# A change to a kernel

A Trainium2 kernel in raw Bass. Each change is traced through the code before it is run; then its result is given, and at the end why.

## The inputs

From the reference program:

~~~python
D_MODEL = 1024
BATCH = 1
SEQ = 256
DEPTH = 2
CHUNK = 64
N_A_LAYERS = DEPTH // 2
N_B_LAYERS = DEPTH - N_A_LAYERS
N_DENSE_LAYERS = (DEPTH + 1) // 2
N_MOE_LAYERS = DEPTH // 2
A_HEADS = 8
A_HEAD_DIM = D_MODEL // A_HEADS
A_WIDTH = A_HEADS * A_HEAD_DIM
A_CONV = 4
A_IN_COLS = 4 * A_WIDTH + 2 * A_HEADS
B_Q_HEADS = 16
B_KV_HEADS = 4
B_HEAD_DIM = 64
B_GROUP = B_Q_HEADS // B_KV_HEADS
WINDOW = 128
WINDOW_CHUNKS = WINDOW // CHUNK
BAND = (WINDOW_CHUNKS + 1) * CHUNK
REL_BUCKETS = 32
REL_MAX_DIST = 128
D_FF = 2816
N_EXPERTS = 8
TOP_K = 2
D_FF_EXPERT = 3584
MOE_BLOCK = 256
EPS = 1e-6
kernel_name = "hybrid_yoco_deltanet_swa_sink_moe"
_drawn_inputs = setup_inputs
def setup_inputs(seed: int = 0) -> dict:
    key = jax.random.key(seed)
    ks = iter(jax.random.split(key, 32))
    f32 = jnp.float32
    def nrm(shape, scale):
        return jax.random.normal(next(ks), shape, f32) * scale
    def gain(shape):
        return 1.0 + nrm(shape, 0.02)
    dt = jnp.exp(jax.random.uniform(next(ks), (N_A_LAYERS, A_HEADS), f32,
                                    math.log(1e-3), math.log(1e-1)))
    return {
        "x": nrm((BATCH, SEQ, D_MODEL), 1.0),
        "attn_norm_w": gain((DEPTH, D_MODEL)),
        "ffn_norm_w": gain((DEPTH, D_MODEL)),
        "a_w_in": nrm((N_A_LAYERS, D_MODEL, A_IN_COLS), D_MODEL ** -0.5),
        "a_conv_w": nrm((N_A_LAYERS, A_CONV, 3 * A_WIDTH), A_CONV ** -0.5),
        "a_a_log": jnp.log(jax.random.uniform(next(ks), (N_A_LAYERS, A_HEADS), f32, 1.0, 16.0)),
        "a_dt_bias": dt + jnp.log(-jnp.expm1(-dt)),
        "a_onorm_w": gain((N_A_LAYERS, A_HEAD_DIM)),
        "a_w_out": nrm((N_A_LAYERS, A_WIDTH, D_MODEL), A_WIDTH ** -0.5),
        "kv_norm_w": gain((D_MODEL,)),
        "w_kv": nrm((D_MODEL, 2 * B_KV_HEADS * B_HEAD_DIM), D_MODEL ** -0.5),
        "b_w_q": nrm((N_B_LAYERS, D_MODEL, B_Q_HEADS * B_HEAD_DIM), D_MODEL ** -0.5),
        "b_sinks": nrm((N_B_LAYERS, B_Q_HEADS), 0.5),
        "b_w_o": nrm((N_B_LAYERS, B_Q_HEADS * B_HEAD_DIM, D_MODEL), (B_Q_HEADS * B_HEAD_DIM) ** -0.5),
        "rel_bias": nrm((REL_BUCKETS, B_Q_HEADS), 0.5),
        "ffn_w_gate": nrm((N_DENSE_LAYERS, D_MODEL, D_FF), D_MODEL ** -0.5),
        "ffn_w_up": nrm((N_DENSE_LAYERS, D_MODEL, D_FF), D_MODEL ** -0.5),
        "ffn_w_down": nrm((N_DENSE_LAYERS, D_FF, D_MODEL), D_FF ** -0.5),
        "moe_router": nrm((N_MOE_LAYERS, D_MODEL, N_EXPERTS), D_MODEL ** -0.5),
        "moe_w_gate": nrm((N_MOE_LAYERS, N_EXPERTS, D_MODEL, D_FF_EXPERT), D_MODEL ** -0.5),
        "moe_w_up": nrm((N_MOE_LAYERS, N_EXPERTS, D_MODEL, D_FF_EXPERT), D_MODEL ** -0.5),
        "moe_w_down": nrm((N_MOE_LAYERS, N_EXPERTS, D_FF_EXPERT, D_MODEL), D_FF_EXPERT ** -0.5),
        "final_norm_w": gain((D_MODEL,)),
    }
def setup_inputs(seed=0):
    import zlib
    import numpy as np
    out = dict(_drawn_inputs(seed))
    spreads = {}
    factors = {'kv_norm_w': 4.477, 'b_sinks': 40.213, 'final_norm_w': 7.971}
    for name, (base, spread) in spreads.items():
        noise = np.random.default_rng([zlib.crc32(name.encode()), seed]).standard_normal(out[name].shape)
        drawn = base * np.exp(spread * noise) if base else spread * noise
        out[name] = __import__('jax').numpy.asarray(drawn.astype(out[name].dtype))
    for name, factor in factors.items():
        out[name] = (out[name] * factor).astype(out[name].dtype)
    return out
~~~

## The kernel

This version passes the check below. Parts that the changes do not touch are left out, as marked.

~~~python
import math
from contextlib import ExitStack
import numpy as np
import concourse.bass as bass
from concourse import mybir
F32 = mybir.dt.float32
F32R = mybir.dt.float32r
I32 = mybir.dt.int32
U32 = mybir.dt.uint32
ALU = mybir.AluOpType
ACT = mybir.ActivationFunctionType
AX = mybir.AxisListType
P = 128
T, D = 256, 1024
NT, KT = T // P, D // P
C = 64
NC = T // C
H, DH = 8, 128
NU = NT * H
CONV = 4
QH, KVH, HD = 16, 4, 64
PAIRS = QH // 2
BAND = 3 * C
BUCKETS, MAX_DIST = 32, 128
RELS = BAND + C - 1
FF, FS = 2816, 256
# ... lines 27 to 32 stand in the diff
EPS = 1e-6
LEVELS = 6
def bucket_table():
    rel = np.arange(RELS) - (2 * C + C - 1)
    nb = BUCKETS // 2
    exact = nb // 2
    dist = np.abs(rel)
# ... lines 40 to 44 left out
def constants():
# ... lines 46 to 60 left out
    add("later", same & (r[:, None] > r[None, :]))
# ... lines 62 to 79 left out
class Chain:
    def __init__(self, eng, sem):
        self.eng, self.sem, self.base, self.n = eng, sem, 0, 0
    def __call__(self, ins):
        self.n += 1
        ins.then_inc(self.sem, 1)
# ... lines 86 to 92 left out
def trunk(nc, ins, consts, cat, out):
    ctx = ExitStack()
    with ctx:
        def sb(name, shape, dt=F32):
            return ctx.enter_context(nc.sbuf_tensor(name, shape, dt))
        def sem(name):
            return ctx.enter_context(nc.semaphore(name))
        slot0 = -(-nc.sbuf_base // 64) * 64
        slot_space = sb("slot_space", [P, 3 * KT * 512 + 16])
        slot = [nc.alloc_sbuf_tensor_at(f"weights{k}", [P, KT * 512], F32, offset=slot0 + 4 * k * KT * 512)
# ... lines 103 to 106 left out
        xt = nc.alloc_sbuf_tensor_at("xt", [P, KT, T], F32, offset=xt0)
# ... lines 108 to 111 left out
        cst = sb("cst", [P, consts.shape[1]])
# ... lines 113 to 124 left out
        qhi = [rounded(f"qkv_hi{k}", 4096, ws0 + 4 * o_) for k, o_ in enumerate((11776, 16896))]
        qlo = [rounded(f"qkv_lo{k}", 4096, slot0 + 4 * k * KT * 512) for k in range(3)]
        x0h = rounded("qkv_x_hi", KT * T, ws0 + 4 * 24064)
        x0l = rounded("qkv_x_lo", KT * T, xn0)
# ... lines 129 to 134 left out
        bank = [ctx.enter_context(nc.psum_tensor(f"bank{k}", [P, 512], F32)) for k in range(8)]
        bias_rows = nc.dram_tensor("bias_rows", (QH, RELS + 1), F32, kind="Internal")
        def K(name):
            o, n = cat[name]
            return cst[:, o:o + n]
        def view(t, off, *dims):
            n = 1
            for d in dims:
                n *= d
            v = t[:, off:off + n]
            if len(dims) == 2:
                return v.rearrange("p (a b) -> p a b", b=dims[1])
            if len(dims) == 3:
                return v.rearrange("p (a b c) -> p a b c", b=dims[1], c=dims[2])
            return v
# ... lines 150 to 153 left out
        g8 = [view(s, 0, KT, 512) for s in slot]
        d4 = [view(s, 0, 4, D) for s in slot]
        kq = view(ws, 0, 2, H, T)
        vT = view(ws, 4096, H, T)
        conv = view(ws, 6144, 2, T)
        sq = view(ws, 6656, 2, H, T)
# ... lines 160 to 168 left out
        lgtri = view(ws, 20992, NU, C)
# ... lines 170 to 172 left out
        dec = view(ws, 23040, NU, C)
# ... lines 174 to 199 left out
        cw = view(sm, 24, CONV * 24)
# ... lines 201 to 241 left out
        half = view(sm, 694, 2)
# ... lines 243 to 247 left out
        loaded = [sem(f"loaded{k}") for k in range(3)]
        s_ss, s_rstd, s_xn, s_tp = sem("s_ss"), sem("s_rstd"), sem("s_xn"), sem("s_tp")
        s_xta, s_xtv = sem("s_xta"), sem("s_xtv")
        s_xth, s_xtl = sem("s_xth"), sem("s_xtl")
        q_hi, q_lo, q_lop, s_x0h, s_x0l = (sem(n) for n in ("q_hi", "q_lo", "q_lop", "s_x0h", "s_x0l"))
        s_h = sem("s_h")
# ... lines 254 to 260 stand in the diff
        s_gc, s_eg = sem("s_gc"), sem("s_eg")
        s_sq, s_sumsq, s_ssq, s_rkq = sem("s_sq"), sem("s_sumsq"), sem("s_ssq"), sem("s_rkq")
        s_brk, s_bme, s_egq, s_xg = sem("s_brk"), sem("s_bme"), sem("s_egq"), sem("s_xg")
        s_cwin, s_tlin, s_cst2, s_bexp = sem("s_cwin"), sem("s_tlin"), sem("s_cst2"), sem("s_bexp")
        s_lgtri, s_decmm, s_dec, s_bmm = sem("s_lgtri"), sem("s_decmm"), sem("s_dec"), sem("s_bmm")
        s_dbeta, s_gram, s_U = sem("s_dbeta"), sem("s_gram"), sem("s_U")
# ... lines 267 to 294 left out
        w_in, conv_w = ins["a_w_in"], ins["a_conv_w"]
        NATIVE = {0: 0, 2: 1, 3: 2, 4: 3}
        first_gate = view(slot[1], KT * FS, KT, FS)
        class Mlp:
            def __init__(self, g, u, t, d, act, hid, hT, hTl, first, cols):
                self.g, self.u, self.t, self.d, self.act, self.hid, self.hT, self.hTl = g, u, t, d, act, hid, hT, hTl
                self.first, self.cols = first, cols
# ... lines 302 to 306 left out
        def cols(w, c0, n):
            return w[:, c0:c0 + n].rearrange("(k p) n -> p k n", p=P)
        @block.sync
        def _(sp):
            sp.dma_start(h[:, :, :], ins["x"][0].rearrange("(t p) d -> p t d", p=P)).then_inc(s_x, 16)
            def load(k, dst, src, free=None, count=0):
                if free is not None:
                    sp.wait_ge(free, count)
# ... lines 315 to 321 stand in the diff
                    load(c % 3, g8[c % 3], cols(w, c0, 512), s_proj, 4 * (c - 3) + 4)
                else:
                    load(c % 3, g8[c % 3], cols(w, c0, 512), s_gate_mm, 2)
            wg, wu, wd = ins["ffn_w_gate"][0], ins["ffn_w_up"][0], ins["ffn_w_down"][0]
            gf = [view(s, 0, KT, FS) for s in slot]
            df = view(slot[2], 0, 2, D)
# ... lines 328 to 341 left out
            load(0, g8[0], cols(ins["w_kv"], 0, 512), w_lo[0], 2 * NF)
            load(1, g8[1], cols(ins["b_w_q"][0], 0, 512), w_lo[1], 2 * NF)
            load(2, g8[2], cols(ins["b_w_q"][0], 512, 512), w_lo[2], 2 * NF)
            mg, mu, md = ins["moe_w_gate"][0], ins["moe_w_up"][0], ins["moe_w_down"][0]
            sp.wait_ge(f_g, NF)
            sp.dma_start(view(first_chunk, 0, KT, ES), cols(mg[0], 0, ES)).then_inc(s_first, 16)
            load(0, g8[0], cols(ins["b_w_o"][0], 0, 512), s_vmm2, 1)
            load(1, g8[1], cols(ins["b_w_o"][0], 512, 512), s_qmm, 2)
            load(2, d4[2], md[0][0:ES, :].rearrange("(k p) n -> p k n", p=P), s_qmm, 4)
            load(0, g8[0], cols(mg[0], ES, ES), s_aw, 3)
            load(1, g8[1], cols(mu[0], 0, ES), s_aw, 4)
            load(1, g8[1], cols(mu[0], ES, ES), w_lo[1], 2 * NF + 2)
            sp.wait_ge(s_items, 1)
            n_more = sp.value_load(n_item[0:1, 0:1], min_val=E - 1, max_val=ITEMS - 1)
            def e_load(i, e, e1, last):
                def gu(k, w, x, f, s):
                    load(k, g8[k], w[bass.ds(x, 1), :, bass.ds(f * ES, ES)].rearrange("e (k p) n -> p (e k) n", p=P),
# ... lines 359 to 367 left out
                if not last:
# ... lines 369 to 371 left out
                if not last:
# ... lines 373 to 388 left out
        def _(pool):
            link = Chain(pool, pch)
            pool.dma_start(alog, ins["a_a_log"][0:1, :].to_broadcast([P, H])).then_inc(s_small, 16)
            pool.dma_start(dtb, ins["a_dt_bias"][0:1, :].to_broadcast([P, H])).then_inc(s_small, 16)
            pool.dma_start(onrow, ins["a_onorm_w"][0:1, :].to_broadcast([P, DH])).then_inc(s_small, 16)
            pool.dma_start(sinkrow, ins["b_sinks"][0:1, :].to_broadcast([P, QH])).then_inc(s_small, 16)
            pool.dma_start(relb[0:BUCKETS, :], ins["rel_bias"]).then_inc(s_relb, 16)
            def rstd(dst, src, n, sem_out, inv):
                link(pool.tensor_scalar(src, src, inv, EPS, ALU.mult, ALU.add))
                pool.tensor_tensor(dst, src, n, ALU.pow).then_inc(sem_out, 1)
            half2 = K("minus_half")
            def norm_rstd(k):
                for t in range(NT):
                    pool.wait_ge(s_ss, 2 * k + t + 1)
                    rstd(rs[:, k, t:t + 1], ss[:, k, t:t + 1], half2[:, 0:1], s_rstd, 1.0 / D)
            pool.wait_ge(s_const, 16)
# ... lines 405 to 411 stand in the diff
            pool.wait_ge(s_ssq, 2)
            pool.tensor_tensor(rkq.rearrange("p a b -> p (a b)"), ssq.rearrange("p a b -> p (a b)"), half2,
                               ALU.pow).then_inc(s_rkq, 1)
            pool.wait_ge(s_brk, 1)
            pool.tensor_tensor(dbeta, many(K("eye64"), NU), wide(brk, C), ALU.mult).then_inc(s_dbeta, 1)
            pool.wait_ge(s_rkq, 1)
            pool.tensor_tensor(drq, many(K("eye64"), NU), wide(rkq[:, 1, :], C), ALU.mult).then_inc(s_dbeta, 1)
            pool.dma_start(router[:, :, :], ins["moe_router"][0].rearrange("(k p) n -> p k n", p=P)).then_inc(s_router, 16)
# ... lines 420 to 439 left out
        def _(act):
            link = Chain(act, ach)
            names = [ins["attn_norm_w"][0:1, :], ins["ffn_norm_w"][0:1, :], None,
                     ins["attn_norm_w"][1:2, :], ins["ffn_norm_w"][1:2, :], None]
            names[2] = ins["kv_norm_w"].rearrange("(a n) -> a n", a=1)
            names[5] = ins["final_norm_w"].rearrange("(a n) -> a n", a=1)
            def row_load(k):
                if k >= 2:
                    act.wait_ge(s_xn, 2 * (k - 2) + 2)
                act.dma_start(rows[k % 2][:, :], names[k].to_broadcast([P, D])).then_inc(s_row[k % 2], 16)
            def squares(k, h_done=None, base=0, tiles=range(NT)):
                for t in tiles:
                    if h_done is not None:
                        act.wait_ge(h_done, base + 2 * t + 2)
                    act.activation(xt_junk, h[:, t, :], ACT.Square, accum_out=ss[:, k, t:t + 1]).then_inc(s_ss, 1)
                    if t == 0:
                        act.wait_ge(s_ss, 2 * k + 1)
            def turned(k, groups=range(4)):
                if k not in NATIVE:
                    for g in groups:
                        t, q = divmod(g, 2)
                        act.wait_ge(s_tp, 4 * k + g + 1)
                        act.activation(view(xth, 0, KT, T)[:, 4 * q:4 * q + 4, t * P:(t + 1) * P],
                                       bank[6 + q][:, :].rearrange("p (a b) -> p a b", b=P),
                                       ACT.Copy).then_inc(s_xth, 1)
                    return
                for g in (0, 2):
                    act.wait_ge(s_tp, 4 * k + g + 1)
                    act.activation(xt[:, 0:4, (g // 2) * P:(g // 2 + 1) * P],
                                   bank[6][:, :].rearrange("p (a b) -> p a b", b=P), ACT.Copy).then_inc(s_xta, 1)
            xt_junk = view(ws, 0, D)
            n0 = cat["minus_half"][0] + cat["minus_half"][1]
            act.dma_start(cst[:, 0:n0], consts[:, 0:n0]).then_inc(s_const, 16)
            row_load(0)
            act.dma_start(convrow[0:96, :], conv_w[0].rearrange("j (t c) -> (j t) c", c=P)).then_inc(s_cwin, 16)
# ... lines 475 to 503 stand in the diff
            act.wait_ge(s_small, 16 * 4)
            act.activation(alog, alog, ACT.Exp).then_inc(s_soft, 1)
# ... lines 506 to 527 stand in the diff
                               bank[[4, 6][n % 2]][:, :], ACT.Silu).then_inc(s_gate, 1)
            for lv in range(1, LEVELS):
                for g in range(2):
                    n = 2 * lv + g
                    act.wait_ge(s_X, n + 1)
                    act.activation(xs[:, g * 8:(g + 1) * 8, :], bank[g][:, :].rearrange("p (a b) -> p a b", b=C),
                                   ACT.Copy).then_inc(s_xs, 1)
            for g in range(2):
                act.wait_ge(s_wmm, g + 1)
                for par in range(2):
                    act.activation(wT[:, 8 * g:8 * g + 8, par, :], bank[2 + par][:, :].rearrange("p (a b) -> p a b", b=C),
                                   ACT.Copy).then_inc(s_w, 1)
            for n in range(NC):
                t, par = divmod(n, 2)
                r = slice(par * C, par * C + C)
# ... lines 543 to 547 left out
                for hh in range(H):
                    un = t * H + hh
                    a = act.activation(o2[r, hh, :], bank[2 + hh // 4][r, (hh % 4) * DH:(hh % 4 + 1) * DH],
                                       ACT.Copy, scale=egq[r, un:un + 1])
                a.then_inc(s_o1, 1)
            for g in range(4):
                act.wait_ge(s_otp, g + 1)
                act.activation(xt[:, 4 * (g % 2):4 * (g % 2) + 4, (g // 2) * P:(g // 2 + 1) * P],
                               bank[(5, 7, 0, 1)[g]][:, :].rearrange("p (a b) -> p a b", b=P),
                               ACT.Copy).then_inc(s_ot, 1)
            def w_round(m, k, s, freed=None, count=0):
                n = m.cols // 2
                seen = {0: PRE[0], 1: PRE[1], 2: PRE[2]}[k] if m is ffn else PRE_M[k]
                act.wait_ge(loaded[k], s * 16 + 16 * (seen + 1))
                if freed is not None:
                    act.wait_ge(freed, count)
                for j in range(2):
                    act.activation(whi[k][:, j * n:(j + 1) * n], slot[k][:, j * n:(j + 1) * n],
                                   ACT.Copy).then_inc(w_hi[k], 1)
            w_round(ffn, 1, 0)
            act.wait_ge(s_first_f, 16)
            for j in range(2):
                act.activation(view(whi[0], 1024 * j, 4, FS), first_gate[:, 4 * j:4 * j + 4, :],
                               ACT.Copy).then_inc(w_hi[0], 1)
# ... lines 572 to 576 left out
            def silu(m, s, first=False):
# ... lines 578 to 580 left out
                act.activation(act_h, bank[0][:, :], ACT.Silu).then_inc(m.act, 1)
            def hid_round(m, s):
                act.wait_ge(m.t, s + 1)
                act.activation(hTh[:, :], bank[2][:, :], ACT.Copy).then_inc(m.hT, 1)
# ... lines 585 to 607 left out
            act.activation(kN.rearrange("p a b -> p (a b)"), bank[0][:, :], ACT.Copy).then_inc(s_kT, 1)
# ... lines 609 to 620 left out
            for g in range(4):
                act.wait_ge(s_qmm, g + 1)
                act.activation(qT2[:, 2 * g:2 * g + 2, :], bank[3 + g % 2][:, :].rearrange("p (a b) -> p a b", b=T),
                               ACT.Copy, scale=HD ** -0.5).then_inc(s_qT, 1)
# ... lines 625 to 630 left out
            for n in range(NC):
                for g in range(PAIRS // 2):
# ... lines 633 to 638 left out
                    src = bank[6 + m % 2][:, :].rearrange("p (a b) -> p a b", b=P)
                    dst = pT[m % 2]
                    if nk == 1 or w == P:
                        act.activation(dst[0:w, 0:2 * nk, :], src[0:w, 0:2 * nk, :], ACT.Copy).then_inc(s_pTc, 2)
                    else:
                        act.activation(dst[:, 0:2, :], src[:, 0:2, :], ACT.Copy).then_inc(s_pTc, 1)
                        act.activation(dst[0:w, 2:4, :], src[0:w, 2:4, :], ACT.Copy).then_inc(s_pTc, 1)
            act.wait_ge(s_first, 16)
            for j in range(2):
                w_ = slice(2048 * j, 2048 * j + 2048)
                act.activation(whi[0][:, w_], first_chunk[:, w_], ACT.Copy).then_inc(w_hi[0], 1)
# ... lines 650 to 654 left out
            def gathered(n):
                for q in range(2):
                    act.wait_ge(m_gath, n * 2 + (q + 1))
                    act.activation(xeh[:, q * 512:(q + 1) * 512], bank[5 + q][:, :], ACT.Copy).then_inc(m_X, 1)
            def turned_back(i):
                act.wait_ge(m_Pt, i + 1)
                act.activation(PT, bank[7][:, 0:T], ACT.Copy).then_inc(m_PT, 1)
            def out_half(i):
                act.wait_ge(m_d, i * NE + NE)
                act.activation(ye[:, 0:512], bank[3][:, :], ACT.Copy).then_inc(m_y, 1)
            def e_pass(i, last):
# ... lines 666 to 670 left out
                rounds(moe, s0 + (NE - 1), extra=None if last else lambda: gathered(i + 1), more=not last, down=not last)
                if not last:
# ... lines 673 to 689 left out
        def _(dve):
# ... lines 691 to 700 left out
            def turned(k):
                for g in (1, 3):
                    dve.wait_ge(s_tp, 4 * k + g + 1)
                    dve.tensor_copy(xt[:, 4:8, (g // 2) * P:(g // 2 + 1) * P],
                                    bank[7][:, :].rearrange("p (a b) -> p a b", b=P)).then_inc(s_xtv, 1)
            norm_xn(0)
            turned(0)
# ... lines 708 to 719 stand in the diff
                                                  in1=dst[:, sh:T], op0=ALU.mult, op1=ALU.add)
                    if sh < CONV - 1:
# ... lines 722 to 738 stand in the diff
            dve.wait_ge(s_bexp, 1)
            dve.wait_ge(s_small, 16 * 4)
            tail = view(bank[5], 0, NT, 16)
            link(dve.tensor_tensor(spx, tail[:, :, 8:16], many(dtb, NT), ALU.add))
            spf, nxf, mxf, lgf = (v.rearrange("p a b -> p (a b)") for v in (spx, nx, mx, lg))
            dve.scalar_tensor_tensor(out=nxf, in0=spf, scalar=-1.0, in1=spf, op0=ALU.mult, op1=ALU.min).then_inc(s_nx, 1)
# ... lines 745 to 747 left out
            for ct in range(4, 6):
                convolve(ct)
# ... lines 750 to 754 left out
            dve.wait_ge(s_cst2, 16)
            dve.tensor_tensor(lgtri, many(K("tri"), NU), wide(lgf, C), ALU.mult).then_inc(s_lgtri, 1)
            for ct in range(6, 20):
                convolve(ct)
# ... lines 759 to 761 left out
            for ct in range(20, 21):
                convolve(ct)
# ... lines 764 to 770 left out
            for ct in range(21, 24):
                convolve(ct)
            for g in range(4):
                dve.wait_ge(s_kvt, g + 1)
                src = bank[[5, 7][g % 2]][:, :].rearrange("p (a b) -> p a b", b=DH)
                us = slice(4 * g, 4 * g + 4)
                link(dve.tensor_tensor(kb[:, us, :], src, wide(kbs[:, us], DH), ALU.mult))
                dve.tensor_tensor(kd[:, us, :], src, wide(kds[:, us], DH), ALU.mult).then_inc(s_kvs, 1)
            dve.wait_ge(s_dec, 2)
            link(dve.tensor_tensor(dec, dec, wide(rkq[:, 0, :], C), ALU.mult))
            link(dve.tensor_tensor(decs, dec, many(K("strict"), NU), ALU.mult))
            link(dve.tensor_tensor(dec, dec, many(K("tri"), NU), ALU.mult))
            for g in range(4):
                dve.wait_ge(s_bmm, g + 1)
                m_ = (decs if g < 2 else dec)[:, 8 * (g % 2):8 * (g % 2) + 8, :]
# ... lines 786 to 788 left out
            for b in range(4):
# ... lines 790 to 793 left out
                dve.tensor_tensor(aT[:, us, :], gr[:, :, 1, :], dec[:, us, :], ALU.mult).then_inc(s_U, 1)
# ... lines 795 to 802 left out
            for lv in range(LEVELS):
                for g in range(2):
# ... lines 805 to 807 left out
                    dve.tensor_tensor(um[:, us, :], U[:, us, :], many(K(f"level{lv}"), 8), ALU.mult).then_inc(s_um, 1)
                if lv == 0:
                    dve.wait_ge(s_um, 2)
                for g in range(2):
                    us = slice(8 * g, 8 * g + 8)
                    if lv == 0:
                        link(dve.tensor_tensor(tT[:, us, :], eye, um[:, us, :], ALU.subtract))
                        dve.wait_ge(s_X, g + 1)
                        dve.tensor_tensor(tm[:, us, :], eye, bank[g][:, :].rearrange("p (a b) -> p a b", b=C),
                                          ALU.subtract).then_inc(s_T, 1)
                    else:
# ... lines 819 to 824 left out
                        dve.tensor_tensor(t_, t_, half_cols(bank[[4, 6][g]][:, :].rearrange("p (a b) -> p a b", b=C),
                                                            lv, 1), ALU.subtract).then_inc(s_T, 1)
# ... lines 827 to 842 left out
            for n in range(NC):
# ... lines 844 to 848 left out
                for q in range(2):
                    dve.tensor_tensor(vnew[r, 4 * q:4 * q + 4, :], u[r, t * H + 4 * q:t * H + 4 * q + 4, :],
                                      bank[q][r, :].rearrange("p (a b) -> p a b", b=DH), ALU.subtract).then_inc(s_v, 1)
                if n < NC - 1:
                    dve.wait_ge(s_smm, n + 1)
                    for hh in range(H):
                        c0 = 32 + 16 * par + t * H + hh
# ... lines 856 to 876 left out
            def add_h(t, sem_in, base, banks, first):
# ... lines 878 to 881 left out
                dve.wait_ge(s_h, first + 2 * t + 2)
            def w_rest(m, k, s):
                n = m.cols // 2
                for j in range(2):
                    dve.wait_ge(w_hi[k], s * 2 + (2 * m.first + j + 1))
                    c = slice(j * n, j * n + n)
                    dve.tensor_tensor(wlo[k][:, c], slot[k][:, c], whi[k][:, c].bitcast(F32),
                                      ALU.subtract).then_inc(w_lo[k], 1)
            def x_rest(t):
                for q in range(2):
                    dve.wait_ge(s_xth, 2 * t + q + 1)
                    v = lambda x: view(x, 0, KT, T)[:, 4 * q:4 * q + 4, t * P:(t + 1) * P]
                    dve.tensor_tensor(v(xtl), bank[6 + q][:, :].rearrange("p (a b) -> p a b", b=P),
                                      v(xth).bitcast(F32), ALU.subtract).then_inc(s_xtl, 1)
            w_rest(ffn, 1, 0)
            for j in range(2):
                dve.wait_ge(w_hi[0], j + 1)
                dve.tensor_tensor(view(wlo[0], 1024 * j, 4, FS), first_gate[:, 4 * j:4 * j + 4, :],
                                  view(whi[0], 1024 * j, 4, FS).bitcast(F32), ALU.subtract).then_inc(w_lo[0], 1)
# ... lines 901 to 912 left out
            def hid_rest(m, s):
                dve.wait_ge(m.hT, s + 1)
                dve.tensor_tensor(hTl[:, :], bank[2][:, :], hTh[:, :].bitcast(F32), ALU.subtract).then_inc(m.hTl, 1)
# ... lines 916 to 954 left out
            for n in range(NC):
# ... lines 956 to 974 left out
                dve.tensor_tensor(s_[:, :, k0:k1], s_[:, :, k0:k1], wide(mxa, L), ALU.subtract).then_inc(s_sub, 1)
# ... lines 976 to 991 left out
            for j in range(2):
                dve.wait_ge(w_hi[0], 2 * NF + j + 1)
                w_ = slice(2048 * j, 2048 * j + 2048)
                dve.tensor_tensor(wlo[0][:, w_], first_chunk[:, w_], whi[0][:, w_].bitcast(F32),
                                  ALU.subtract).then_inc(w_lo[0], 1)
# ... lines 997 to 1007 left out
            dve.tensor_tensor(gt[:, :, 1], top8[:, :, 1], top8[:, :, 0], ALU.subtract).then_inc(s_gd, 1)
# ... lines 1009 to 1023 left out
            for t in range(NT):
                dve.tensor_scalar(Pm[:, t, :], K("iota"), pos[:, t, 0:1], None, ALU.is_equal).then_inc(m_P, 1)
            def one_hot(n):
                link(dve.tensor_copy(posc, posi[:, :, bass.ds(n, 1)].rearrange("p a b -> p (a b)")))
                for t in range(NT):
                    dve.tensor_scalar(Pm[:, t, :], K("iota"), posc[:, t:t + 1], None, ALU.is_equal).then_inc(m_P, 1)
            def gathered(n):
                for q in range(2):
                    dve.wait_ge(m_X, n * 2 + (q + 1))
                    c = slice(q * 512, (q + 1) * 512)
                    dve.tensor_tensor(xel[:, c], bank[5 + q][:, :], xeh[:, c].bitcast(F32),
                                      ALU.subtract).then_inc(m_Xl, 1)
# ... lines 1036 to 1101 left out
        def _(pe):
            ident = K("ident")
            def turn(k, tiles=range(NT)):
                for t in tiles:
                    pe.wait_ge(s_xn, 2 * k + t + 1)
                    for q in range(2):
# ... lines 1108 to 1111 left out
                        for j in range(4):
                            kt = 4 * q + j
                            m = pe.transpose(bank[6 + q][:, j * P:(j + 1) * P], xn[:, t, kt * P:(kt + 1) * P], ident)
# ... lines 1115 to 1125 left out
            pe.transpose(bank[7][:, 0:96], convrow[0:96, :], ident[0:96, 0:96]).then_inc(s_cwt, 1)
            tail = view(bank[5], 0, NT, 16)
            pe.wait_ge(s_tlin, 16)
            for t in range(NT):
                for kt in range(KT):
                    m = pe.matmul(tail[:, t, :], xt[:, kt, t * P:(t + 1) * P], wtail[:, kt, :],
                                  start=kt == 0, stop=kt == KT - 1)
            m.then_inc(s_tail, 1)
            def product(dst, ah, al, bh, bl, start, stop):
# ... lines 1135 to 1161 stand in the diff
                    b = bank[[4, 6][t]]
                    if c == 7:
                        pe.wait_ge(s_gate, t + 1)
                    for kt in range(KT):
                        m = pe.matmul(b[:, :], xt[:, kt, t * P:(t + 1) * P], g8[c % 3][:, kt, :],
                                      start=kt == 0, stop=kt == KT - 1)
                    m.then_inc(s_gate_mm, 1)
            def token_major(src, g):
                for j in range(4):
                    t, hh = divmod(4 * g + j, H)
                    m = pe.transpose(bank[[5, 7][g % 2]][:, j * P:(j + 1) * P], src[:, hh, t * P:(t + 1) * P], ident)
# ... lines 1173 to 1177 left out
            pe.wait_ge(s_cst2, 16)
            gc = bank[7]
            pe.matmul(gc[:, 0:16], K("upto"), lgf, start=True, stop=True)
            pe.matmul(gc[:, 16:32], K("later"), lgf, start=True, stop=True)
            for par in range(2):
                m = pe.matmul(gc[:, 32 + 16 * par:48 + 16 * par], K(f"chunk{par}"), lgf, start=True, stop=True)
# ... lines 1184 to 1190 stand in the diff
            qkv(4)
            pe.wait_ge(s_sq, 2)
            for a_ in range(2):
                for un in range(NU):
                    t, hh = divmod(un, H)
                    m = pe.matmul(bank[4][:, a_ * NU + un:a_ * NU + un + 1], sq[:, a_, hh, t * P:(t + 1) * P],
# ... lines 1197 to 1203 stand in the diff
                if g >= 2:
                    pe.wait_ge(s_kvs, g - 1)
                token_major(kq[:, 0, :, :], g)
            pe.wait_ge(s_ssq, 2)
            for g in range(4):
                if g % 2 == 0:
# ... lines 1210 to 1212 left out
                pe.matmul(bank[[4, 6, 5, 7][g]][:, :], K("chunk_ones"),
                          (dbeta if g < 2 else drq)[:, 8 * (g % 2):8 * (g % 2) + 8, :].rearrange("p a b -> p (a b)"),
                          start=True, stop=True).then_inc(s_bmm, 1)
            pe.wait_ge(s_conv, 24)
            pe.wait_ge(s_dec, 2)
            for b in range(4):
                for j in range(4):
                    t, hh = divmod(4 * b + j, H)
                    for par in range(2):
                        tok = slice(t * P + par * C, t * P + par * C + C)
                        m = pe.matmul(view(bank[b], 0, 4, 2, C)[par * C:par * C + C, j, :, :], kq[:, 0, hh, tok],
                                      kq[:, :, hh, tok], start=True, stop=True)
# ... lines 1225 to 1227 left out
            pe.wait_ge(s_silu, 24)
            pe.wait_ge(s_bme, 4)
            for g in range(4):
# ... lines 1231 to 1234 left out
                token_major(vT, g)
            pe.wait_ge(s_gate, 4)
            pe.wait_ge(s_U, 4)
            for lv in range(LEVELS):
                for g in range(2):
# ... lines 1240 to 1242 left out
                    for j in range(8):
                        for par in range(2):
                            r = slice(par * C, par * C + C)
                            m = pe.matmul(bank[g][r, j * C:(j + 1) * C], um[r, 8 * g + j, :],
                                          tm[r, 8 * g + j, :] if lv else K("eye64")[r, :], start=True, stop=True)
# ... lines 1248 to 1325 left out
            def project(t, slots, counts, banks, done, halves=range(2)):
                for q in halves:
                    pe.wait_ge(loaded[slots[q]], 16 * counts[q])
# ... lines 1329 to 1346 left out
            def f_tile(k, s, t):
                wh, wl = view(whi[k], 0, KT, FS), view(wlo[k], 0, KT, FS)
# ... lines 1349 to 1366 left out
            def f_down(s, start, stop):
                pe.wait_ge(f_hTl, s + 1)
                pe.wait_ge(w_lo[2], s * 2 + 2)
                wh, wl = view(whi[2], 0, 2, D), view(wlo[2], 0, 2, D)
# ... lines 1371 to 1408 left out
            pe.wait_ge(loaded[0], 16 * (PRE_A[0] + 1))
# ... lines 1410 to 1425 left out
            for c in range(2):
                k = 1 + c
                pe.wait_ge(loaded[k], 16 * (PRE_A[k] + 1))
# ... lines 1429 to 1510 left out
            pe.matmul(bank[4][:, 16:24], K("ones"), sel[:, 1, :], start=False, stop=True).then_inc(s_posmm, 1)
            def gather(n):
                for q in range(2):
                    for j in range(4):
                        kt = 4 * q + j
# ... lines 1516 to 1534 left out
            def e_proj(k, s, done, free=None):
                if free is not None:
                    pe.wait_ge(free, s)
                wh, wl = view(whi[k], 0, KT, ES), view(wlo[k], 0, KT, ES)
                for kt in range(KT):
                    if kt % 4 == 0:
                        pe.wait_ge(w_lo[k], s * 2 + (2 * NF + kt // 4 + 1))
# ... lines 1542 to 1549 left out
            def e_down(s, start, stop):
                pe.wait_ge(m_hTl, s + 1)
                wh, wl = view(whi[2], 0, 4, D), view(wlo[2], 0, 4, D)
# ... lines 1553 to 1567 left out
            def e_pass(i, last):
# ... lines 1569 to 1572 left out
                def ahead():
# ... lines 1574 to 1600 left out
def kernel(**inputs):
# ... lines 1602 to 1611 left out
    consts = nc.dram_tensor("in_consts", table.shape, F32, kind="ExternalInput").ap()
# ... lines 1613 to 1615 left out
~~~

## The check

Each version is built for the chip and then run in the instruction-level simulator with its race detector on. The run must end, and the outputs must be finite and agree with the reference within bounds. A version can fail by a data race, a semaphore race, a deadlock, NaN or inf, wrong values, a read of memory that it has not written, or a refusal by the build. The simulator fills memory that was never written with NaN and refuses most reads of bytes that still belong to an earlier tile.

## Change 1, to the kernel above

~~~diff
--- before.py
+++ after.py
@@ -27,6 +27,7 @@
 E, TOPK = 8, 2
 FE, ES = 3584, 512
 NF, NE = FF // FS, FE // ES
+COLS = [2, 3, 0, 1, 4, 5, 6, 7]
 BLOCK = 128
 OVER = TOPK * T // (BLOCK + 1)
 ITEMS = E + OVER
@@ -254,7 +255,7 @@
         w_hi = [sem(f"w_hi{k}") for k in range(3)]
         w_lo = [sem(f"w_lo{k}") for k in range(3)]
         pch, ach, vch = sem("pool_chain"), sem("act_chain"), sem("dve_chain")
-        s_cwt, s_cw = sem("s_cwt"), sem("s_cw")
+        s_cwt, s_cw, s_tap = sem("s_cwt"), sem("s_cw"), sem("s_tap")
         s_proj, s_conv, s_silu = sem("s_proj"), sem("s_conv"), sem("s_silu")
         s_gate_mm, s_gate = sem("s_gate_mm"), sem("s_gate")
         s_tail, s_nx, s_soft, s_lg = (sem(n) for n in ("s_tail", "s_nx", "s_soft", "s_lg"))
@@ -315,7 +316,7 @@
                 sp.dma_start(dst, src).then_inc(loaded[k], 16)
             sp.wait_ge(s_const, 16)
             for c in range(10):
-                w, c0 = (w_in[0], 512 * c) if c < 8 else (ins["a_w_out"][0], 512 * (c - 8))
+                w, c0 = (w_in[0], 512 * COLS[c]) if c < 8 else (ins["a_w_out"][0], 512 * (c - 8))
                 if c < 3:
                     load(c, g8[c], cols(w, c0, 512))
                 elif c < 9:
@@ -405,7 +406,7 @@
             norm_rstd(0)
             pool.memset(S, 0.0).then_inc(s_S, 1)
             for c in range(1, 6):
-                pool.wait_ge(q_hi, 2 * c)
+                pool.wait_ge(q_hi, 2 * c + 2)
                 w_ = slice(2048, 4096)
                 pool.tensor_tensor(qlo[c % 3][:, w_], slot[c % 3][:, w_], qhi[(c + 1) % 2][:, w_].bitcast(F32),
                                    ALU.subtract).then_inc(q_lop, 1)
@@ -475,29 +476,43 @@
             act.dma_start(wtail, w_in[0][:, 4 * D:4 * D + 16].rearrange("(k p) n -> p k n", p=P)).then_inc(s_tlin, 16)
             act.wait_ge(s_x, 16)
             squares(0)
-            act.dma_start(cst[:, n0:], consts[:, n0:]).then_inc(s_cst2, 16)
-            row_load(1)
             turned(0)
             for t in range(NT):
                 act.wait_ge(s_xta, t + 1)
                 act.wait_ge(s_xtv, t + 1)
                 act.activation(view(x0h, 0, KT, T)[:, :, t * P:(t + 1) * P], xt[:, :, t * P:(t + 1) * P],
                                ACT.Copy).then_inc(s_x0h, 1)
-            def q_round(c):
-                act.wait_ge(loaded[c % 3], 16 * (c // 3 + 1))
-                if c >= 3:
-                    act.wait_ge(s_proj, 4 * (c - 2) + 4)
-                for j in range(2):
-                    w_ = slice(2048 * j, 2048 * j + 2048)
-                    act.activation(qhi[(c + 1) % 2][:, w_], slot[c % 3][:, w_], ACT.Copy).then_inc(q_hi, 1)
-            def conv_silu(ct):
-                if ct % 4 == 0 and ct < 20:
-                    q_round(ct // 4 + 1)
-                act.wait_ge(s_conv, ct + 1)
-                dst = kq[:, 1, ct, :] if ct < 8 else kq[:, 0, ct - 8, :] if ct < 16 else vT[:, ct - 16, :]
-                act.activation(dst, conv[:, ct % 2, :], ACT.Silu).then_inc(s_silu, 1)
-            for ct in range(4):
-                conv_silu(ct)
+            def q_round(c, j):
+                if j == 0:
+                    act.wait_ge(loaded[c % 3], 16 * (c // 3 + 1))
+                    if c >= 2:
+                        act.wait_ge(s_proj, 4 * (c - 2) + 4)
+                w_ = slice(2048 * j, 2048 * j + 2048)
+                act.activation(qhi[(c + 1) % 2][:, w_], slot[c % 3][:, w_], ACT.Copy).then_inc(q_hi, 1)
+            def conv_silu(n):
+                act.wait_ge(s_conv, n + 1)
+                dst = kq[:, 0, n, :] if n < 8 else kq[:, 1, n - 8, :] if n < 16 else vT[:, n - 16, :]
+                act.activation(dst, conv[:, n % 2, :], ACT.Silu).then_inc(s_silu, 1)
+            def first_tap(n):
+                c = n // 4 + 1
+                ahead = n % 4 == 0 and c < 6
+                if ahead:
+                    q_round(c, 0)
+                if n:
+                    conv_silu(n - 1)
+                if ahead:
+                    q_round(c, 1)
+                ct = 4 * COLS[n // 4] + n % 4
+                act.wait_ge(s_proj, n + 1)
+                act.activation(conv[:, n % 2, :], bank[n % 4][:, 0:T], ACT.Copy,
+                               scale=cw[:, 72 + ct:73 + ct]).then_inc(s_tap, 1)
+            for j in range(2):
+                q_round(0, j)
+            act.dma_start(cst[:, n0:], consts[:, n0:]).then_inc(s_cst2, 16)
+            row_load(1)
+            act.wait_ge(s_cw, 1)
+            for n in range(4):
+                first_tap(n)
             act.wait_ge(s_tail, 1)
             tail = view(bank[5], 0, NT, 16)
             act.activation(beta, tail[:, :, 0:8], ACT.Exp, scale=-1.0).then_inc(s_bexp, 1)
@@ -506,22 +521,21 @@
             act.wait_ge(s_nx, 1)
             link(act.activation(nx, nx, ACT.Exp))
             act.activation(nx, nx, ACT.Ln, bias=K("one")).then_inc(s_soft, 1)
-            for ct in range(4, 8):
-                conv_silu(ct)
+            for n in range(4, 8):
+                first_tap(n)
             act.wait_ge(s_gc, 1)
             act.activation(eg, bank[7][:, 0:64], ACT.Exp).then_inc(s_eg, 1)
             for g in range(2):
                 act.wait_ge(s_decmm, g + 1)
-                act.activation(dec[:, g * 8:(g + 1) * 8, :], bank[2 + g][:, :].rearrange("p (a b) -> p a b", b=C),
+                act.activation(dec[:, g * 8:(g + 1) * 8, :], bank[5 + g][:, :].rearrange("p (a b) -> p a b", b=C),
                                ACT.Exp).then_inc(s_dec, 1)
-            for a_ in (1, 0):
-                act.wait_ge(s_silu, 16 - 8 * a_)
-                act.activation(sq[:, a_, :, :], kq[:, a_, :, :], ACT.Square).then_inc(s_sq, 1)
-                if a_:
-                    for ct in range(8, 16):
-                        conv_silu(ct)
-            for ct in range(16, 24):
-                conv_silu(ct)
+            for n in range(8, 24):
+                first_tap(n)
+                if n in (8, 16):
+                    a_ = n // 8 - 1
+                    act.wait_ge(s_silu, n)
+                    act.activation(sq[:, a_, :, :], kq[:, a_, :, :], ACT.Square).then_inc(s_sq, 1)
+            conv_silu(23)
             for n in range(4):
                 act.wait_ge(s_gate_mm, n + 1)
                 act.activation(xn[:, n % 2, (n // 2) * 512:(n // 2 + 1) * 512],
@@ -708,12 +722,24 @@
             dve.wait_ge(s_cwt, 1)
             dve.tensor_copy(cw, bank[7][:, 0:96]).then_inc(s_cw, 1)
             dve.wait_ge(s_cw, 1)
-            def convolve(ct):
-                dve.wait_ge(s_proj, ct + 1)
-                if ct >= 2:
-                    dve.wait_ge(s_silu, ct - 1)
-                src, dst = bank[ct % 2], conv[:, ct % 2, :]
-                link(dve.tensor_scalar(dst, src[:, 0:T], cw[:, 72 + ct:73 + ct], None, ALU.mult))
+            for t in range(NT):
+                dve.wait_ge(s_x0h, t + 1)
+                v = lambda x: view(x, 0, KT, T)[:, :, t * P:(t + 1) * P]
+                dve.tensor_tensor(v(x0l), xt[:, :, t * P:(t + 1) * P], v(x0h).bitcast(F32),
+                                  ALU.subtract).then_inc(s_x0l, 1)
+            def q_rest(c, j):
+                dve.wait_ge(q_hi, 2 * c + j + 1)
+                w_ = slice(2048 * j, 2048 * j + 2048)
+                dve.tensor_tensor(qlo[c % 3][:, w_], slot[c % 3][:, w_], qhi[(c + 1) % 2][:, w_].bitcast(F32),
+                                  ALU.subtract).then_inc(q_lo, 1)
+            for j in range(2):
+                q_rest(0, j)
+            def convolve(n):
+                if n % 4 == 0 and n < 20:
+                    q_rest(n // 4 + 1, 0)
+                ct = 4 * COLS[n // 4] + n % 4
+                dve.wait_ge(s_tap, n + 1)
+                src, dst = bank[n % 4], conv[:, n % 2, :]
                 for sh in range(1, CONV):
                     w = (CONV - 1 - sh) * 24 + ct
                     i_ = dve.scalar_tensor_tensor(out=dst[:, sh:T], in0=src[:, 0:T - sh], scalar=cw[:, w:w + 1],
@@ -722,17 +748,6 @@
                         link(i_)
                     else:
                         i_.then_inc(s_conv, 1)
-                if ct == 0:
-                    for t in range(NT):
-                        dve.wait_ge(s_x0h, t + 1)
-                        v = lambda x: view(x, 0, KT, T)[:, :, t * P:(t + 1) * P]
-                        dve.tensor_tensor(v(x0l), xt[:, :, t * P:(t + 1) * P], v(x0h).bitcast(F32),
-                                          ALU.subtract).then_inc(s_x0l, 1)
-                if ct % 4 == 0 and ct < 20:
-                    c = ct // 4 + 1
-                    dve.wait_ge(q_hi, 2 * c - 1)
-                    dve.tensor_tensor(qlo[c % 3][:, 0:2048], slot[c % 3][:, 0:2048],
-                                      qhi[(c + 1) % 2][:, 0:2048].bitcast(F32), ALU.subtract).then_inc(q_lo, 1)
             for ct in range(4):
                 convolve(ct)
             bf = beta.rearrange("p a b -> p (a b)")
@@ -1135,27 +1150,29 @@
                 pe.matmul(dst, ah, bh, start=start, stop=False, skip_group_check=True)
                 pe.matmul(dst, ah, bl, start=False, stop=False, skip_group_check=True)
                 return pe.matmul(dst, al, bh, start=False, stop=stop, skip_group_check=True)
+            def qkv_tile(c, j, half):
+                wh, wl = view(qhi[(c + 1) % 2], 0, KT, 512), view(qlo[c % 3], 0, KT, 512)
+                xh_, xl_ = view(x0h, 0, KT, T), view(x0l, 0, KT, T)
+                col = slice(j * P, (j + 1) * P)
+                for kt in range(4 * half, 4 * half + 4):
+                    m = product(bank[j][:, 0:T], wh[:, kt, col], wl[:, kt, col], xh_[:, kt, :], xl_[:, kt, :],
+                                kt == 0, kt == KT - 1)
+                if half:
+                    m.then_inc(s_proj, 1)
             def qkv(c):
-                if c:
+                if c == 0:
                     pe.wait_ge(s_x0l, 2)
-                    pe.wait_ge(q_lo, c)
-                    pe.wait_ge(q_lop, c)
-                else:
-                    pe.wait_ge(loaded[c % 3], 16 * (c // 3 + 1))
+                    for half in range(2):
+                        pe.wait_ge(q_lo, half + 1)
+                        for j in range(4):
+                            qkv_tile(0, j, half)
+                    return
                 for j in range(4):
-                    ct = 4 * c + j
-                    if ct >= 2:
-                        pe.wait_ge(s_conv, ct - 1)
-                    col = slice(j * P, (j + 1) * P)
-                    for kt in range(KT):
-                        dst, first, last = bank[ct % 2][:, 0:T], kt == 0, kt == KT - 1
-                        if c:
-                            wh, wl = view(qhi[(c + 1) % 2], 0, KT, 512), view(qlo[c % 3], 0, KT, 512)
-                            m = product(dst, wh[:, kt, col], wl[:, kt, col], view(x0h, 0, KT, T)[:, kt, :],
-                                        view(x0l, 0, KT, T)[:, kt, :], first, last)
-                        else:
-                            m = pe.matmul(dst, g8[c % 3][:, kt, col], xt[:, kt, :], start=first, stop=last)
-                    m.then_inc(s_proj, 1)
+                    pe.wait_ge(s_conv, 4 * (c - 1) + j + 1)
+                    for half in range(2):
+                        if j == 0:
+                            pe.wait_ge(*((q_lo, c + 2), (q_lop, c))[half])
+                        qkv_tile(c, j, half)
             def gate(c):
                 pe.wait_ge(loaded[c % 3], 16 * (c // 3 + 1))
                 for t in range(NT):
@@ -1184,7 +1201,7 @@
             m.then_inc(s_gc, 1)
             pe.wait_ge(s_lgtri, 1)
             for g in range(2):
-                pe.matmul(bank[2 + g][:, :], K("later"), lgtri[:, 8 * g:8 * g + 8, :].rearrange("p a b -> p (a b)"),
+                pe.matmul(bank[5 + g][:, :], K("later"), lgtri[:, 8 * g:8 * g + 8, :].rearrange("p a b -> p (a b)"),
                           start=True, stop=True).then_inc(s_decmm, 1)
             qkv(2)
             qkv(3)
@@ -1197,7 +1214,7 @@
                                   K("one"), start=True, stop=True)
             m.then_inc(s_sumsq, 1)
             pe.wait_ge(s_eg, 1)
-            pe.wait_ge(s_nx, 1)
+            pe.wait_ge(s_dec, 2)
             for g in range(4):
                 if g == 2:
                     qkv(5)
~~~

### Trace

1. Hunks in order.
- `COLS = [2, 3, 0, 1, 4, 5, 6, 7]`: chunk order of `a_w_in`.
- `s_tap` is new; `s_cw` gains a waiter.
- SP source columns become `512 * COLS[c]`; slots and free waits stay.
- Pool waits `q_hi` at `2 * c + 2`.
- ACT: late `s_cst2` load and `row_load(1)`; `q_round` split by half with chunk 0 added; new `first_tap` writes `conv` from banks 0-3; dec read from banks 5 and 6; squares at n=8 and 16.
- DVE: x0l moved forward; `q_rest`; `convolve` without its first multiply and without the `s_silu` wait.
- PE: `qkv` over four banks, chunk 0 as a split product; decmm in banks 5, 6; `s_nx` wait becomes `s_dec` 2.

2. Do columns, taps and destinations agree? n=0: COLS[0]=2, columns 1024.., ct=8, destination `kq[:, 0, 0, :]`; the old code put ct 8 in `kq[:, 0, ct - 8, :]`. n=7: chunk 1, COLS 3, ct=15, head 7. n=8: COLS[2]=0, ct=0, `kq[:, 1, 0, :]`, as before. n=16..23 give ct 16..23 and vT 0..7. Tap columns are `72 + ct` in ACT and `(CONV - 1 - sh) * 24 + ct` in DVE. Chunks 6 and 7 load unchanged columns. The mapping is exact.

3. `q_hi` counts. ACT adds 2 per chunk from chunk 0, so chunk c half j makes 2c+j+1. DVE waits for exactly `2 * c + j + 1`; Pool waits 2c+2: c=1 at 4, c=5 at 12, total 12. `q_lo`: 2 from chunk 0, then one per chunk, so chunk c half 0 is c+2, and PE waits `(q_lo, c + 2)`. `q_lop` reaches c for chunk c. Each semaphore has one incrementing engine.

4. In-place lows: `qlo[k]` lies at the same address as `slot[k]`. Can DVE overwrite a half before ACT has read it? The `q_hi` count is from that very half's Copy. Can SP reload too soon? Chunk 3 waits `s_proj` 4, chunk 5 waits 12, all after PE read the slot, and PE had waited for the DVE and Pool writes.

5. `qhi[(c+1)%2]`: chunk 0 uses index 1, chunk 1 index 0, chunk 2 index 1 again with `s_proj` 4; chunk 5 waits `s_proj` 16, the end of chunk 3. PE waited for chunk c-2's subtractions before its last matmuls, so DVE and Pool have finished reading too. Index 1 covers ws 16896..20992 and is now written earlier than before. Printed views near it (`lgtri` at 20992, `conv` at 6144, `sq` up to 10752) do not overlap it. The views of lines 160-168, and where `wtail` and `convrow` lie, are left out.

6. x0l is laid over xn. Writing t=0 as [kt, 0:128] reaches bytes of `xn[:, 1, :]`. Could PE still be transposing tile 1? DVE's own `turned(0)` ends with `s_tp` at 4, so all four transpose groups are complete. The read of x0h waits `s_x0h`. Closed by `dve.wait_ge(s_tp, 4 * k + g + 1)` with g=3.

7. PSUM for the products. `qkv(0)` leaves four groups open, one per bank 0..3, each starting at its kt=0; no `start` falls in another's bank. Half 0 does kt 0-3, half 1 kt 4-7, matching columns 0:2048 and 2048:4096 of the lows. For n=4, PE waits `s_conv` 1 before bank 0; n=23 waits `s_conv` 20 before bank 3. `s_conv` n-3 follows `s_tap` n-3, so both ACT's and DVE's reads are past. ACT and DVE on one bank: DVE reads bank n%4 after `s_tap` n+1, and ACT then moves to the next bank.

8. `conv[:, n % 2, :]`. ACT writes it in `first_tap(n)`; the earlier users are DVE for n-2 and silu n-2. Silu n-2 already waited `s_conv` n-1, and between it and this write stand tap n-1 and the wait for `s_conv` n inside `conv_silu(n - 1)`. That count comes after `s_tap` n from tap n-1, which follows silu n-2 on ACT; the Trainium skill's ScalarE statement is a strict FIFO queue. So the dropped DVE wait on `s_silu` is replaced. DVE's first read of dst waits `s_tap`, and the sh steps keep their `link`.

9. Operands: ACT Copy with a [P,1] scale from SBUF is legal, per the ScalarE page's per-partition pointer operands. `cw` is written by DVE and ACT waits `s_cw` 1. The first `kq` write, at ws 0, lies over `xt_junk`; the second square is behind `s_ss` 2, then rstd, xn, `s_tp`, which ACT waited for.

10. Banks 5 and 6 for decmm. Bank 5 holds the tail: ACT's read raises `s_bexp`, DVE waits it, reads, and later raises `s_lgtri`, which PE waits. A hidden second reader is not visible. Bank 6's old reader is ACT `turned(0)`, ahead of `s_x0h` and then `s_x0l` 2, which PE waited. Next writer of bank 5 is `token_major(..., 0)`, now behind `s_dec` 2; the gate and bmm uses of bank 6 also come later. Does losing `s_nx` hurt? `s_dec` follows `s_decmm`, `s_lgtri` and the DVE work on nx, so it is stronger.

11. Progress at the start. ACT rounds chunk 0 after `loaded[0]`; DVE makes `s_x0l` 2 and `q_lo` 2; PE finishes chunk 0. `first_tap(0)` rounds both halves of chunk 1 before asking `s_proj` 1, so `convolve(0)` gets `q_hi` 3 and then `s_tap` 1. PE tile 4 needs `s_conv` 1, `q_lo` 3, `q_lop` 1: all reachable.

12. Middle. After tap 3 ACT does the tail work; DVE finishes n=3 and serves `s_nx`. `first_tap(4)` needs `s_proj` 4, `s_conv` 4, `s_proj` 5. DVE computes lgtri after n=5, then n=6; ACT's `first_tap(7)` needs `s_conv` 7, obtained. The calls of `qkv(0)` and `qkv(1)` are left out but must stand ahead of gc, given the printed order, so `s_gc` follows tap 7. Decmm then releases ACT to n=8, where chunk 3 needs `loaded[0]` at 32 and `s_proj` 8.

13. End. `first_tap(16)` rounds chunk 5 with `s_proj` 16, runs silu 15, and `s_silu` 16 permits the second square, giving `s_sq` 2 while PE ends `qkv(4)`. PE then does sums, two turns and `qkv(5)`; n=20 starts from `s_conv` 17. Tap 23 plus `conv_silu(23)` makes `s_silu` 24. The gram reads of `kq` are covered by `s_sq` 2, banks 0-3 by `s_conv` 24. DVE lines 759 to 761 and 764 to 770 are unseen.

14. Late constants: `s_cst2` is issued after `q_round(0)`; its printed PE and DVE consumers wait for it. `row_load(1)` has no dependency on this phase. Gate's writes into xn come after silu 23, hence after all PE reads of x0l.

15. Weighing: no fault found. The riskiest new access is ACT's write of `conv[:, n % 2, :]`, closed by `act.wait_ge(s_conv, n + 1)` in `conv_silu(n - 1)` together with ACT order. The remaining doubt is the earlier use of ws 16896..20992 beside hidden views. The forecast is that the version passes.

Verdict before the run: it passes the check (chance of passing: 83 in 100).

### Result

The version passed the check. It also gave the right result on a Trainium2 chip.

## Why change 1 passed

A near version failed with a semaphore race:

~~~text
SemaphoreRace: PE (I-2630) waits for semaphore $119 q_lop >= 1, which can be met by DVE (I-1240) (incremented it to 1) and also by Pool (I-394) (incremented it to 2): on hardware the wait may pass after either.
~~~

From that version to this one:

~~~diff
--- before.py
+++ after.py
@@ -732,5 +732,5 @@
                 w_ = slice(2048 * j, 2048 * j + 2048)
                 dve.tensor_tensor(qlo[c % 3][:, w_], slot[c % 3][:, w_], qhi[(c + 1) % 2][:, w_].bitcast(F32),
-                                  ALU.subtract).then_inc((q_lo, q_lop)[j], 1)
+                                  ALU.subtract).then_inc(q_lo, 1)
             for j in range(2):
                 q_rest(0, j)
@@ -1164,5 +1164,5 @@
                     pe.wait_ge(s_x0l, 2)
                     for half in range(2):
-                        pe.wait_ge((q_lo, q_lop)[half], 1)
+                        pe.wait_ge(q_lo, half + 1)
                         for j in range(4):
                             qkv_tile(0, j, half)
@@ -1172,5 +1172,5 @@
                     for half in range(2):
                         if j == 0:
-                            pe.wait_ge((q_lo, q_lop)[half], c + 1)
+                            pe.wait_ge(*((q_lo, c + 2), (q_lop, c))[half])
                         qkv_tile(c, j, half)
             def gate(c):
@@ -1215,5 +1215,5 @@
             m.then_inc(s_sumsq, 1)
             pe.wait_ge(s_eg, 1)
-            pe.wait_ge(s_nx, 1)
+            pe.wait_ge(s_dec, 2)
             for g in range(4):
                 if g == 2:
~~~

The easiest place to break is the hand-over of the low halves to PE. Chunk 0 is now split entirely by DVE. For chunks 1 to 5 DVE splits half 0 and Pool half 1.

Here `q_rest` always increments `q_lo`: twice for chunk 0, then once per chunk. PE waits `half + 1` for chunk 0, then `c + 2`. `q_lop` is raised by Pool alone, and PE waits `c`. Each count therefore names one engine's work in program order.

The near version used `(q_lo, q_lop)[j]`, so DVE's chunk 0 half 1 raised `q_lop`, and so did Pool. Pool's first subtraction waits only for ACT's `q_hi` 4, and DVE's waits for `q_hi` 2. Nothing orders Pool after DVE. PE's `q_lop >= 1` could pass on Pool's chunk 1 increment while `qlo[0]`, columns 2048 to 4096, still held unsplit weights. The message names this: PE I-2630, DVE I-1240, Pool I-394. The rule, one wait met by unordered increments of two engines, comes from the message, and the missing order from the code.

Hunks 1 to 3 of the near diff remove it. Its fourth hunk, the `s_dec` wait, has no part in this message.

The trace in hindsight. The forecast was right. Step 3 decided it: "Each semaphore has one incrementing engine", with counts `c + 2` and `c` that recount correctly. Steps 7, 8 and 10 close the new bank and `conv` reuse. Step 12's "so `s_gc` follows tap 7" rests on left-out PE calls; ACT's wait stands after tap 7, but no printed line orders PE's increment after that tap, and none needs to. Steps 5, 10 and 13 also leave hidden views, readers or lines open. The simulator pass settles those for the checker, and the chip run gave the right result.

To carry over. When a change moves one producer's share of split work to another engine, list the engines that increment each semaphore. Check for every wait on a shared count that each increment it does not count is ordered after the wait or after the increments it counts, or give each engine its own semaphore and recount the offsets.
